# A change to a kernel

A Trainium2 kernel in Tile. Each change is traced through the code before it is run; then its result is given, and at the end why.

## The inputs

From the reference program:

~~~python
D_MODEL = 1024
BATCH = 1
SEQ = 2048
DEPTH = 2
D_MIX = D_MODEL
DN_HEADS = 4
DN_DK = 128
DN_DV = 128
DN_CONV = 4
DN_CHUNK = 64
DN_WIDTH = DN_HEADS * DN_DV
DN_KEY_WIDTH = DN_HEADS * DN_DK
GLA_HEADS = 4
GLA_DK = 64
GLA_DV = 128
GLA_GATE_RANK = 16
GLA_TAU = 16.0
GLA_CHUNK = 16
GLA_WIDTH = GLA_HEADS * GLA_DV
GLA_KEY_WIDTH = GLA_HEADS * GLA_DK
IN_SIZES = (DN_KEY_WIDTH, DN_KEY_WIDTH, DN_WIDTH,
            DN_WIDTH,
            DN_HEADS, DN_HEADS,
            GLA_KEY_WIDTH, GLA_KEY_WIDTH, GLA_WIDTH,
            GLA_WIDTH,
            GLA_GATE_RANK)
D_IN_PROJ = 3 * 512 + 512 + 4 + 4 + 256 + 256 + 512 + 512 + 16
DEEPNORM_ALPHA = (2.0 * DEPTH) ** 0.25
DEEPNORM_BETA = (8.0 * DEPTH) ** -0.25
NORM_EPS = 1e-6
kernel_name = "hymba_style_gdn_gla_deepnorm"
_drawn_inputs = setup_inputs
def setup_inputs(seed: int = 0) -> dict:
    key = jax.random.key(seed)
    ks = jax.random.split(key, 12)
    f32 = jnp.float32
    x = jax.random.normal(ks[0], (BATCH, SEQ, D_MODEL), f32)
    col_scale = jnp.concatenate([
        jnp.ones((2 * DN_KEY_WIDTH,), f32),
        jnp.full((DN_WIDTH,), DEEPNORM_BETA, f32),
        jnp.ones((DN_WIDTH + 2 * DN_HEADS + 2 * GLA_KEY_WIDTH,), f32),
        jnp.full((GLA_WIDTH,), DEEPNORM_BETA, f32),
        jnp.ones((GLA_WIDTH + GLA_GATE_RANK,), f32)])
    w_in = jax.random.normal(ks[1], (DEPTH, D_MODEL, D_IN_PROJ), f32) * (D_MODEL ** -0.5) * col_scale
    conv_w = jax.random.normal(ks[2], (DEPTH, DN_CONV, DN_KEY_WIDTH * 2 + DN_WIDTH), f32) * (DN_CONV ** -0.5)
    dn_a_log = jnp.log(jax.random.uniform(ks[3], (DEPTH, DN_HEADS), f32, 1.0, 16.0))
    dt = jnp.exp(jax.random.uniform(ks[4], (DEPTH, DN_HEADS), f32, math.log(1e-3), math.log(1e-1)))
    dn_dt_bias = dt + jnp.log(-jnp.expm1(-dt))
    gla_gate_w2 = jax.random.normal(ks[5], (DEPTH, GLA_GATE_RANK, GLA_KEY_WIDTH), f32) * (GLA_GATE_RANK ** -0.5)
    gla_gate_b = 0.1 * jax.random.normal(ks[6], (DEPTH, GLA_KEY_WIDTH), f32)
    dn_norm_g = 1.0 + 0.02 * jax.random.normal(ks[7], (DEPTH, DN_DV), f32)
    gla_norm_g = 1.0 + 0.02 * jax.random.normal(ks[8], (DEPTH, GLA_DV), f32)
    w_out = jax.random.normal(ks[9], (DEPTH, D_MIX, D_MODEL), f32) * (D_MIX ** -0.5) * DEEPNORM_BETA
    ln_g = 1.0 + 0.02 * jax.random.normal(ks[10], (DEPTH, D_MODEL), f32)
    ln_b = 0.02 * jax.random.normal(ks[11], (DEPTH, D_MODEL), f32)
    return {"x": x, "w_in": w_in, "conv_w": conv_w, "dn_a_log": dn_a_log,
            "dn_dt_bias": dn_dt_bias, "gla_gate_w2": gla_gate_w2, "gla_gate_b": gla_gate_b,
            "dn_norm_g": dn_norm_g, "gla_norm_g": gla_norm_g, "w_out": w_out,
            "ln_g": ln_g, "ln_b": ln_b}
def setup_inputs(seed=0):
    import zlib
    import numpy as np
    out = dict(_drawn_inputs(seed))
    spreads = {}
    factors = {'gla_gate_b': 5.837, 'dn_norm_g': 8.0, 'gla_norm_g': 8.0}
    for name, (base, spread) in spreads.items():
        noise = np.random.default_rng([zlib.crc32(name.encode()), seed]).standard_normal(out[name].shape)
        drawn = base * np.exp(spread * noise) if base else spread * noise
        out[name] = __import__('jax').numpy.asarray(drawn.astype(out[name].dtype))
    for name, factor in factors.items():
        out[name] = (out[name] * factor).astype(out[name].dtype)
    return out
~~~

## The kernel

This version passes the check below.

~~~python
import math
from contextlib import ExitStack
from functools import partial
import concourse.bass as bass
import concourse.tile as tile
from concourse import mybir
from concourse._compat import with_exitstack
F32 = mybir.dt.float32
F32R = mybir.dt.float32r
U8 = mybir.dt.uint8
AF = mybir.ActivationFunctionType
ALU = mybir.AluOpType
AX = mybir.AxisListType
PSUM = bass.MemoryType.PSUM
DRAM = bass.MemoryType.DRAM
P = 128
D = 1024
KT = D // P
BLK = 512
NC = BLK // P
HALF = 1024
NB = HALF // BLK
NCH = HALF // P
EPS = 1e-6
TAU = 16.0
Q0, K0, V0, Z0, B0, GQ0, GK0, GV0, GZ0, GR0 = 0, 512, 1024, 1536, 2048, 2056, 2312, 2568, 3080, 3592
SLOTS = {"xt": 4, "wh": 3, "wl": 3, "wr": 2, "oT": 10, "kT": 3, "kd": 3, "dec": 2, "U": 2, "Nn": 2, "lf": 2, "g4": 4,
         "qT": 2, "vb": 2, "raw": 2, "y": 3, "o": 2, "cc": 4, "ncc": 2, "sk": 2, "rk": 4, "sqq": 2, "ssd": 2, "rsd": 2,
         "ssq": 2, "rs": 2, "edec": 2, "bst": 2, "bmv": 2, "rst": 2, "nb": 2, "U32": 2}
BANKS = {"pj": 2, "tr": 3, "ch": 2, "mg": 1}
LEVELS_BLOCK = (64, 32, 16)
LEVELS_MASK = (8, 4, 2, 1)
@with_exitstack
def hymba_trunk(ctx: ExitStack, tc, x, w_in, conv_w, dn_a_log, dn_dt_bias, gla_gate_w2, gla_gate_b,
                dn_norm_g, gla_norm_g, w_out, ln_g, ln_b, out):
    nc = tc.nc
    depth = w_in.shape[0]
    seq = x.shape[1]
    n_half = seq // HALF
    alpha = (2.0 * 2) ** 0.25
    cp = ctx.enter_context(tc.tile_pool(name="cp", bufs=1))
    sb = ctx.enter_context(tc.tile_pool(name="sb", bufs=2))
    ps = ctx.enter_context(tc.tile_pool(name="ps", bufs=2, space=PSUM))
    dr = ctx.enter_context(tc.tile_pool(name="dr", bufs=2, space=DRAM))
    uid = [0]
    def T(shape, tag, dt=F32):
        uid[0] += 1
        return sb.tile(shape, dt, tag=tag, name=f"{tag}_{uid[0]}", bufs=SLOTS.get(tag, 1))
    def PS(shape, tag):
        uid[0] += 1
        return ps.tile(shape, F32, tag=tag, name=f"{tag}_{uid[0]}", bufs=BANKS[tag])
    def C(shape, name, dt=F32):
        return cp.tile(shape, dt, tag=name, name=name)
    def small(w, tag):
        return T([P, w], tag)
    ident = C([P, P], "ident")
    tri = C([P, P], "tri")
    strict = C([P, P], "strict")
    ones = C([P, P], "ones")
    nc.gpsimd.memset(ones, 1.0)
    nc.gpsimd.affine_select(out=ident, in_=ones, pattern=[[1, P]], base=0, channel_multiplier=-1,
                            compare_op=ALU.is_equal, fill=0.0)
    nc.gpsimd.affine_select(out=tri, in_=ones, pattern=[[1, P]], base=0, channel_multiplier=-1,
                            compare_op=ALU.is_ge, fill=0.0)
    nc.gpsimd.affine_select(out=strict, in_=ones, pattern=[[-1, P]], base=0, channel_multiplier=1,
                            compare_op=ALU.is_gt, fill=0.0)
    mhalf = C([P, 8], "mhalf")
    nc.gpsimd.memset(mhalf, -0.5)
    phalf = C([P, 8], "phalf")
    nc.gpsimd.memset(phalf, 0.5)
    m0 = C([P, P], "m0")
    nc.gpsimd.tensor_copy(m0, ident)
    nc.gpsimd.memset(m0[0:64, 64:128], 1.0)
    for r in (0, 64):
        nc.gpsimd.memset(m0[r:r + 32, r + 32:r + 64], 1.0)
    for r in (0, 32, 64, 96):
        nc.gpsimd.memset(m0[r:r + 16, r + 16:r + 32], 1.0)
    lmask = {}
    for s in LEVELS_MASK:
        n = 64 // s
        t1 = T([P, 64], "tmp")
        nc.gpsimd.affine_select(out=t1.rearrange("p (n s) -> p n s", s=s),
                                in_=ones[:, 0:64].rearrange("p (n s) -> p n s", s=s),
                                pattern=[[-2 * s, n], [0, s]], base=0, channel_multiplier=1,
                                compare_op=ALU.is_ge, fill=0.0)
        nc.gpsimd.affine_select(out=t1.rearrange("p (n s) -> p n s", s=s),
                                in_=t1.rearrange("p (n s) -> p n s", s=s),
                                pattern=[[2 * s, n], [0, s]], base=s - 1, channel_multiplier=-1,
                                compare_op=ALU.is_ge, fill=0.0)
        m = C([P, 64], f"lm{s}", U8)
        nc.gpsimd.tensor_copy(m, t1)
        lmask[s] = m
    oh8 = C([P, 8], "oh8")
    nc.gpsimd.affine_select(out=oh8, in_=ones[:, 0:8], pattern=[[-16, 8]], base=0, channel_multiplier=1,
                            compare_op=ALU.is_ge, fill=0.0)
    nc.gpsimd.affine_select(out=oh8, in_=oh8, pattern=[[16, 8]], base=15, channel_multiplier=-1,
                            compare_op=ALU.is_ge, fill=0.0)
    bd4 = C([P, 4], "bd4")
    nc.gpsimd.affine_select(out=bd4, in_=ones[:, 0:4], pattern=[[-32, 4]], base=0, channel_multiplier=1,
                            compare_op=ALU.is_ge, fill=0.0)
    nc.gpsimd.affine_select(out=bd4, in_=bd4, pattern=[[32, 4]], base=31, channel_multiplier=-1,
                            compare_op=ALU.is_ge, fill=0.0)
    tinit = C([P, 4, 32], "tinit")
    nc.gpsimd.memset(tinit, 0.0)
    for r in range(4):
        nc.vector.tensor_copy(tinit[:, r, :].rearrange("p (g r) -> p g r", r=4)[:, :, r], oh8)
    halo = C([P, 12, 3], "halo")
    qpad = [C([P, NC, 2, 64], f"qpad{i}") for i in range(2)]
    for t in qpad:
        nc.gpsimd.memset(t, 0.0)
    cw = C([P, 48], "cw")
    cwh = C([P, 48], "cwh")
    gd = C([P, 1], "gd")
    gg = C([P, 1], "gg")
    w2b = C([17, 256], "w2b")
    dtb = C([P, 4], "dtb")
    nega = C([P, 4], "nega")
    def bc(ap, n):
        return ap.unsqueeze(2).to_broadcast([ap.shape[0], ap.shape[1], n])
    def load_w(src, n_k, width_parts, k0=0):
        raw = T([P, n_k, sum(w for _, w in width_parts)], "wr")
        o = 0
        for c0, w in width_parts:
            nc.sync.dma_start(raw[:, :, o:o + w],
                              src[k0 * P:(k0 + n_k) * P, c0:c0 + w].rearrange("(k p) c -> p k c", p=P))
            o += w
        hi = T([P, n_k, o], "wh", F32R)
        nc.scalar.copy(hi, raw)
        lo = T([P, n_k, o], "wl", F32R)
        nc.vector.tensor_tensor(out=lo, in0=raw, in1=hi.bitcast(F32), op=ALU.subtract)
        return hi, lo
    def load_group(l, c0):
        return load_w(w_in[l], KT, [(c0, P)])
    later, anchor, tables = [], [], []
    def issue_after(ins, prev):
        tc.add_manual_dep(ins.ins, prev.ins.name,
                          mybir.DependencyInfo(mybir.DependencyClass.NoSync, mybir.DependencyReason.DATA),
                          reason="order")
    def run_later():
        while later:
            later.pop(0)()
    def proj_group(w, xtb):
        hi, lo = w
        xh, xl = xtb
        acc = PS([P, BLK], "pj")
        for k in range(KT):
            nc.tensor.matmul(acc, hi[:, k, :], xh[:, k, :], start=(k == 0), stop=False)
            nc.tensor.matmul(acc, hi[:, k, :], xl[:, k, :], start=False, stop=False)
        for k in range(KT):
            nc.tensor.matmul(acc, lo[:, k, :], xh[:, k, :], start=False, stop=(k == KT - 1))
        return acc
    def load_row(src, t):
        row = T([P, D], "g4")
        nc.sync.dma_start(row, src[t:t + P, :])
        return row
    def prep_xt(rows):
        hi = T([P, KT, BLK], "xt", F32R)
        lo = T([P, KT, BLK], "xt", F32R)
        for c in range(NC):
            row = rows[c]
            for kk in range(0, KT, 4):
                pt = PS([P, 4, P], "tr")
                for j in range(4):
                    nc.tensor.transpose(pt[:, j, :], row[:, (kk + j) * P:(kk + j + 1) * P], ident)
                h = hi[:, kk:kk + 4, c * P:(c + 1) * P]
                nc.scalar.copy(h, pt)
                nc.vector.tensor_tensor(out=lo[:, kk:kk + 4, c * P:(c + 1) * P], in0=pt,
                                        in1=h.bitcast(F32), op=ALU.subtract)
        return hi, lo
    def layer_params(l):
        nc.gpsimd.memset(halo, 0.0)
        cwr = T([48, P], "Tb")
        nc.sync.dma_start(cwr, conv_w[l].rearrange("k (g p) -> (k g) p", p=P))
        pt = PS([P, 48], "tr")
        nc.tensor.transpose(pt, cwr, ident[:48, :48])
        nc.vector.tensor_copy(cw, pt)
        nc.vector.tensor_scalar(out=cwh, in0=cw, scalar1=0.5, scalar2=None, op0=ALU.mult)
        nc.sync.dma_start(gd, dn_norm_g[l].rearrange("(p o) -> p o", o=1))
        nc.sync.dma_start(gg, gla_norm_g[l].rearrange("(p o) -> p o", o=1))
        nc.sync.dma_start(w2b[0:16, :], gla_gate_w2[l])
        nc.sync.dma_start(w2b[16:17, :], gla_gate_b[l].rearrange("(o e) -> o e", o=1))
        nc.sync.dma_start(dtb, dn_dt_bias[l].partition_broadcast(P))
        nc.sync.dma_start(nega, dn_a_log[l].partition_broadcast(P))
        nc.scalar.activation(nega, nega, AF.Exp)
        nc.vector.tensor_scalar(out=nega, in0=nega, scalar1=-1.0, scalar2=None, op0=ALU.mult)
    def load_v(l, p, with_small, between=lambda: None):
        parts = [(GV0 + 256 * p, 256)]
        if with_small:
            parts += [(B0, 8), (GR0, 16)]
        ws = []
        for k0, n in (((0, 3), (3, 3), (6, 2)) if with_small else ((0, 4), (4, 4))):
            h, lo = load_w(w_in[l], n, parts, k0)
            between()
            ws += [(h[:, i, :], lo[:, i, :]) for i in range(n)]
        return ws
    def proj_v(ws, xtb, b, sm):
        wd = ws[0][0].shape[-1]
        v = T([P, NC, 256], "g4")
        xh, xl = xtb
        for c in range(NC):
            acc = PS([P, BLK], "pj")[:, 0:wd]
            cs = slice(c * P, (c + 1) * P)
            for k in range(KT):
                nc.tensor.matmul(acc, xh[:, k, cs], ws[k][0], start=(k == 0), stop=False)
                nc.tensor.matmul(acc, xh[:, k, cs], ws[k][1], start=False, stop=False)
            for k in range(KT):
                nc.tensor.matmul(acc, xl[:, k, cs], ws[k][0], start=False, stop=(k == KT - 1))
            nc.scalar.copy(v[:, c, :], acc[:, 0:256])
            if wd > 256:
                nc.scalar.copy(sm[:, b * NC + c, :], acc[:, 256:280])
        return v
    def dn_gates(sm):
        W = NCH * 4
        v3 = lambda t: t.rearrange("p (c h) -> p c h", h=4)
        beta = small(W, "beta")
        tables.append(tc.keep_in_program_order(nc.scalar.preload_act_table_set("natural_log_exp_and_others")))
        issue_after(nc.scalar.activation(v3(beta), sm[:, :, 0:4], AF.Exp, scale=-1.0), tables[-1])
        nc.vector.tensor_scalar(out=beta, in0=beta, scalar1=1.0, scalar2=None, op0=ALU.add)
        nc.vector.reciprocal(beta, beta)
        g = small(W, "g")
        nc.vector.tensor_tensor(out=v3(g), in0=sm[:, :, 4:8],
                                in1=dtb.unsqueeze(1).to_broadcast([P, NCH, 4]), op=ALU.add)
        e = small(W, "ge")
        nc.scalar.activation(e, g, AF.Abs)
        nc.scalar.activation(e, e, AF.Exp, scale=-1.0)
        nc.scalar.activation(e, e, AF.Ln, bias=1.0)
        nc.vector.scalar_tensor_tensor(out=g, in0=g, scalar=0.0, in1=e, op0=ALU.max, op1=ALU.add)
        nc.vector.tensor_tensor(out=v3(g), in0=v3(g), in1=nega.unsqueeze(1).to_broadcast([P, NCH, 4]),
                                op=ALU.mult)
        pg = PS([P, 3, W], "ch")
        nc.tensor.matmul(pg[:, 0, :], tri, g, start=True, stop=True)
        nc.tensor.matmul(pg[:, 1, :], strict, g, start=True, stop=True)
        nc.tensor.matmul(pg[:, 2, :], ones, g, start=True, stop=True)
        eg = T([P, 4, W], "eg")
        nc.scalar.activation(eg[:, 0:3, :], pg, AF.Exp)
        nc.vector.tensor_scalar(out=eg[:, 3, :], in0=eg[:, 0, :], scalar1=-1.0, scalar2=None, op0=ALU.mult)
        gc = small(W, "gc")
        nc.vector.tensor_copy(gc, pg[:, 0, :])
        pr = PS([W, P], "ch")
        nc.tensor.matmul(pr, g, tri, start=True, stop=True)
        row = T([W, P], "Tb")
        nc.vector.tensor_copy(row, pr)
        grow = dr.tile([NCH, 4, P], F32, tag="gr", name=f"gr_{uid[0]}", bufs=2)
        nc.sync.dma_start(grow.rearrange("c h t -> (c h) t"), row)
        return (beta, eg), (gc, grow)
    def dn_decay(cums, n, decd):
        gc, grow = cums
        h, b = divmod(n, NB)
        d = T([P, NC, P], "dec")
        nc.sync.dma_start(d, grow[b * NC:(b + 1) * NC, h, :].unsqueeze(0).to_broadcast([P, NC, P]))
        for c in range(NC):
            i = (b * NC + c) * 4 + h
            r = nc.scalar.activation(d[:, c, :], d[:, c, :], AF.Relu, scale=-1.0, bias=gc[:, i:i + 1])
            if n == 0 and c == 0:
                issue_after(r, anchor[-1])
        nc.scalar.activation(d, d, AF.Exp, scale=-1.0)
        nc.gpsimd.affine_select(out=d, in_=d, pattern=[[0, NC], [1, P]], base=0, channel_multiplier=-1,
                                compare_op=ALU.is_ge, fill=0.0)
        nc.sync.dma_start(decd[n].rearrange("p (c t) -> p c t", c=NC), d)
    def gla_gates(sm, p, b):
        pt = PS([16, NC, P], "tr")
        for c in range(NC):
            nc.tensor.transpose(pt[:, c, :], sm[:, b * NC + c, 8:24], ident)
        grT = T([17, BLK], "y")
        nc.gpsimd.memset(grT, 1.0)
        nc.vector.tensor_copy(grT[0:16, :], pt.rearrange("p c t -> p (c t)"))
        pz = PS([P, BLK], "tr")
        nc.tensor.matmul(pz, w2b[:, p * P:(p + 1) * P], grT, start=True, stop=True)
        a = T([P, 515], "raw")[:, 0:BLK]
        nc.scalar.activation(a, pz, AF.Abs)
        issue_after(nc.scalar.activation(a, a, AF.Exp, scale=-1.0), tables[-1])
        nc.scalar.activation(a, a, AF.Ln, bias=1.0)
        nc.vector.scalar_tensor_tensor(out=a, in0=pz, scalar=0.0, in1=a, op0=ALU.min, op1=ALU.subtract)
        B = T([P, BLK], "lf")
        for c in range(NC):
            cs = slice(c * P, (c + 1) * P)
            nc.vector.tensor_tensor_scan(out=B[:, cs], data0=ones, data1=a[:, cs], initial=0.0,
                                         op0=ALU.mult, op1=ALU.add)
        return B
    def finish_head(o, gain):
        pt = PS([P, NC, P], "ch")
        for c in range(NC):
            tc.keep_in_program_order(nc.tensor.transpose(pt[:, c, :], o[:, c, :], ident))
        oT = T([P, BLK], "oT")
        nc.scalar.activation(oT, pt.rearrange("p c t -> p (c t)"), AF.Copy, scale=gain)
        return oT
    def gla_qk(pq, pk):
        qT = T([P, BLK], "qT")
        kT = T([P, BLK], "kT")
        nc.scalar.activation(qT, pq, AF.Copy, scale=0.125)
        nc.scalar.copy(kT, pk)
        return qT, kT
    def gla_block(p, qk, B, v, S):
        it = 1.0 / TAU
        qT, kT = qk
        B3 = B.rearrange("p (c t) -> p c t", c=NC)
        QE = T([P, BLK], "vb")
        EB = T([P, BLK], "y")
        anchor.append(nc.scalar.activation(EB, B, AF.Exp, scale=it))
        nc.vector.tensor_tensor(out=QE, in0=qT, in1=EB, op=ALU.mult)
        edec = small(NC, "edec")
        nc.vector.tensor_copy(edec, EB.rearrange("p (c t) -> p c t", c=NC)[:, :, P - 1])
        A = T([P, NC, 2, P], "g4")
        d0 = [PS([P, NC, P], "tr") for _ in range(2)]
        for h in range(2):
            r = slice(64 * h, 64 * h + 64)
            for c in range(NC):
                cs = slice(c * P, (c + 1) * P)
                nc.tensor.matmul(d0[h][:, c, :], kT[r, cs], qT[r, cs], start=True, stop=True)
        def level(s):
            n = BLK // (2 * s)
            w = T([P, 515], "raw")[:, 0:BLK]
            w3 = w.rearrange("p (n t) -> p n t", n=n)
            Bn = B.rearrange("p (n t) -> p n t", n=n)
            nc.vector.tensor_tensor(out=w3, in0=Bn, in1=Bn[:, :, s - 1:s].to_broadcast([P, n, 2 * s]),
                                    op=ALU.subtract)
            nc.scalar.activation(w3[:, :, 0:s], w3[:, :, 0:s], AF.Exp, scale=-it)
            nc.scalar.activation(w3[:, :, s:], w3[:, :, s:], AF.Exp, scale=it)
            lv = T([P, BLK], "y")
            l3 = lv.rearrange("p (n t) -> p n t", n=n)
            nc.vector.tensor_tensor(out=l3[:, :, 0:s], in0=w3[:, :, 0:s],
                                    in1=kT.rearrange("p (n t) -> p n t", n=n)[:, :, 0:s], op=ALU.mult)
            nc.vector.tensor_tensor(out=l3[:, :, s:], in0=w3[:, :, s:],
                                    in1=qT.rearrange("p (n t) -> p n t", n=n)[:, :, s:], op=ALU.mult)
            return lv
        for s in LEVELS_BLOCK:
            lv = level(s)
            for h in range(2):
                r = slice(64 * h, 64 * h + 64)
                for c in range(NC):
                    for j in range(0, P, 2 * s):
                        nc.tensor.matmul(d0[h][j:j + s, c, j + s:j + 2 * s],
                                         lv[r, c * P + j:c * P + j + s],
                                         lv[r, c * P + j + s:c * P + j + 2 * s], start=True, stop=True)
        run_later()
        for h in range(2):
            nc.vector.tensor_tensor(out=A[:, :, h, :], in0=d0[h], in1=m0.unsqueeze(1).to_broadcast([P, NC, P]),
                                    op=ALU.mult)
        for s in LEVELS_MASK:
            n = BLK // (2 * s)
            q3 = qT.rearrange("p (n t) -> p n t", n=n)[:, :, s:]
            Bn = B.rearrange("p (n t) -> p n t", n=n)
            w = T([P, 515], "raw")[:, 0:BLK]
            if s > 1:
                w3 = w.rearrange("p (n t) -> p n t", n=n)
                nc.vector.tensor_tensor(out=w3, in0=Bn, in1=Bn[:, :, s - 1:s].to_broadcast([P, n, 2 * s]),
                                        op=ALU.subtract)
                nc.scalar.activation(w3[:, :, 0:s], w3[:, :, 0:s], AF.Exp, scale=-it)
                nc.scalar.activation(w3[:, :, s:], w3[:, :, s:], AF.Exp, scale=it)
                e3 = w3[:, :, s:]
                nc.vector.tensor_tensor(out=w3[:, :, 0:s], in0=w3[:, :, 0:s],
                                        in1=kT.rearrange("p (n t) -> p n t", n=n)[:, :, 0:s], op=ALU.mult)
                left = w
            else:
                e3 = w[:, 0:n].unsqueeze(2)
                nc.vector.tensor_tensor(out=e3, in0=Bn[:, :, 1:2], in1=Bn[:, :, 0:1], op=ALU.subtract)
                nc.scalar.activation(e3, e3, AF.Exp, scale=it)
                left = kT
            qp = qpad[s in (8, 2)]
            for h in range(2):
                r = slice(64 * h, 64 * h + 64)
                dst = qp[r, :, h, :].rearrange("p c (n s) -> p c n s", s=s)
                c4 = lambda t: t[r].rearrange("p (c n) s -> p c n s", c=NC)
                nc.vector.tensor_tensor(out=dst, in0=c4(e3), in1=c4(q3), op=ALU.mult)
            pl = PS([P, NC, P], "tr")
            for c in range(NC):
                nc.tensor.matmul(pl[:, c, :], left[:, c * P:(c + 1) * P], qp[:, c].rearrange("p h i -> p (h i)"),
                                 start=True, stop=True)
            dst = A.rearrange("p c h (n t) -> p (c h) n t", t=2 * s)[:, :, :, s:]
            msk = lmask[s].rearrange("p (n s) -> p n s", s=s).unsqueeze(1).to_broadcast([P, 2 * NC, 64 // s, s])
            nc.vector.copy_predicated(dst, msk, pl.rearrange("p c (h n s) -> p (c h) n s", h=2, s=s))
        KE = T([P, 515], "raw")[:, 0:BLK]
        nc.vector.tensor_tensor(out=KE.rearrange("p (c t) -> p c t", c=NC),
                                in0=B3[:, :, P - 1:P].to_broadcast([P, NC, P]), in1=B3, op=ALU.subtract)
        nc.scalar.activation(KE, KE, AF.Exp, scale=it)
        nc.vector.tensor_tensor(out=KE, in0=KE, in1=kT, op=ALU.mult)
        pt = PS([P, NC, P], "tr")
        for c in range(NC):
            nc.tensor.transpose(pt[:, c, :], KE[:, c * P:(c + 1) * P], ident)
        kend = T([P, NC, P], "kd")
        nc.scalar.copy(kend, pt)
        os_ = [T([P, NC, P], "o") for _ in range(2)]
        ssq = small(2 * NC, "ssq")
        for c in range(NC):
            cs = slice(c * P, (c + 1) * P)
            pn = PS([P, P], "mg")
            for h in range(2):
                r = slice(64 * h, 64 * h + 64)
                po = PS([P, P], "ch")
                nc.tensor.matmul(po, A[:, c, h, :], v[:, c, h * P:(h + 1) * P], start=True, stop=False)
                nc.tensor.matmul(po, QE[r, cs], S[r, :], start=False, stop=True)
                nc.scalar.activation(T([P, P], "sq", mybir.dt.bfloat16), po, AF.Square, scale=P ** -0.5, accum_out=ssq[:, 2 * c + h:2 * c + h + 1])
                nc.vector.tensor_copy(os_[h][:, c, :], po)
                nc.tensor.matmul(pn[r, :], kend[:, c, r], v[:, c, h * P:(h + 1) * P], start=True, stop=True)
            nc.vector.scalar_tensor_tensor(out=S, in0=S, scalar=edec[:, c:c + 1], in1=pn, op0=ALU.mult, op1=ALU.add)
            s2 = ssq[:, 2 * c:2 * c + 2]
            nc.vector.tensor_scalar(out=s2, in0=s2, scalar1=EPS, scalar2=None, op0=ALU.add)
            nc.gpsimd.tensor_tensor(out=s2, in0=s2, in1=mhalf[:, 0:2], op=ALU.pow)
            for h in range(2):
                nc.scalar.activation(os_[h][:, c, :], os_[h][:, c, :], AF.Copy, scale=ssq[:, 2 * c + h:2 * c + h + 1])
        return [(os_[h], gg) for h in range(2)]
    def conv_silu(acc, grp, dst_tag, by_tanh=False):
        raw = T([P, 515], "raw")
        nc.gpsimd.tensor_copy(raw[:, 0:3], halo[:, grp, :])
        nc.scalar.copy(raw[:, 3:515], acc)
        nc.gpsimd.tensor_copy(halo[:, grp, :], raw[:, 512:515])
        w = cwh if by_tanh else cw
        y = T([P, BLK], "y")
        nc.scalar.activation(y, acc, AF.Copy, scale=w[:, 36 + grp:37 + grp])
        for k in (2, 1, 0):
            nc.vector.scalar_tensor_tensor(out=y, in0=raw[:, k:k + BLK], scalar=w[:, 12 * k + grp:12 * k + grp + 1],
                                           in1=y, op0=ALU.mult, op1=ALU.add)
        dst = T([P, BLK], dst_tag)
        if by_tanh:
            nc.scalar.activation(dst, y, AF.Tanh)
            nc.vector.scalar_tensor_tensor(out=dst, in0=dst, scalar=1.0, in1=y, op0=ALU.add, op1=ALU.mult)
        else:
            nc.scalar.activation(dst, y, AF.Silu)
        return dst
    def transpose4(src):
        pt = PS([P, NC, P], "tr")
        for c in range(NC):
            nc.tensor.transpose(pt[:, c, :], src[:, c * P:(c + 1) * P], ident)
        return pt
    def sumsq4(pt, dst):
        for c in range(NC):
            nc.scalar.activation(T([P, P], "sq", mybir.dt.bfloat16), pt[:, c, :], AF.Square, accum_out=dst[:, c:c + 1])
    def diag4(Nb):
        return bass.AP(Nb.tensor, Nb.offset, [Nb.ap[0], (4 * 32 + 4, 8), (32, 4), (1, 4)])
    def dn_cols(gates, h, b):
        beta, eg = gates
        hs = lambda t: t.rearrange("p (c h) -> p c h", h=4)[:, b * NC:(b + 1) * NC, h]
        return hs(beta), eg.rearrange("p f (c h) -> p f c h", h=4)[:, :, b * NC:(b + 1) * NC, h]
    def dn_keys(l, h, b, wk, xtb, gates, decd):
        beta, eg = dn_cols(gates, h, b)
        dec = T([P, NC, P], "dec")
        nc.sync.dma_start(dec, decd[h * NB + b].rearrange("p (c t) -> p c t", c=NC))
        kT = conv_silu(proj_group(wk, xtb), 4 + h, "kT", h == 0 and b == 0)
        pt = transpose4(kT)
        sk = small(NC, "sk")
        sumsq4(pt, sk)
        nc.vector.tensor_scalar(out=sk, in0=sk, scalar1=EPS, scalar2=None, op0=ALU.add)
        kd = T([P, NC, P], "kd")
        nc.vector.tensor_tensor(out=kd, in0=pt, in1=bc(eg[:, 1], P), op=ALU.mult)
        cc = small(NC, "cc")
        nc.vector.reciprocal(cc, sk)
        nc.vector.tensor_tensor(out=cc, in0=cc, in1=beta, op=ALU.mult)
        ncc = small(NC, "ncc")
        nc.vector.tensor_scalar(out=ncc, in0=cc, scalar1=-1.0, scalar2=None, op0=ALU.mult)
        rk = small(NC, "rk")
        nc.gpsimd.tensor_tensor(out=rk, in0=sk, in1=phalf[:, 0:NC], op=ALU.pow)
        pk = PS([P, NC, P], "tr")
        for c in range(NC):
            ks = kT[:, c * P:(c + 1) * P]
            nc.tensor.matmul(pk[:, c, :], ks, ks, start=True, stop=True)
        Nn = T([P, NC, P], "Nn")
        for c in range(NC):
            nc.vector.scalar_tensor_tensor(out=Nn[:, c, :], in0=pk[:, c, :], scalar=ncc[:, c:c + 1], in1=dec[:, c, :],
                                           op0=ALU.mult, op1=ALU.mult)
        Nd = T([P, NC, 32], "Nd")
        for r in range(4):
            rs_ = slice(32 * r, 32 * r + 32)
            if r % 2:
                nc.vector.tensor_copy(Nd[rs_], Nn[rs_, :, rs_])
            else:
                nc.scalar.copy(Nd[rs_], Nn[rs_, :, rs_])
        nd = dr.tile([NC, P, 32], F32, tag="nd", name=f"nd_{l}_{h}_{b}_{uid[0]}", bufs=3)
        nc.sync.dma_start(nd.rearrange("c p i -> p c i"), Nd)
        Nb = T([P, 32, 32], "g4")
        nc.sync.dma_start(Nb, nd.rearrange("c (r j) i -> (c r) (j i)", r=4).unsqueeze(0).to_broadcast([8, 16, 1024]))
        V = T([P, 8, 4, 4], "V")
        nc.vector.tensor_copy(V, diag4(Nb))
        nc.gpsimd.memset(V.rearrange("p n j i -> p n (j i)")[:, :, 0:16:5], 1.0)
        t8 = T([P, 8, 2], "t8")
        def axpy(dst, a, m, w):
            nc.vector.tensor_tensor(out=t8[:, :, 0:w], in0=a, in1=m, op=ALU.mult)
            nc.vector.tensor_tensor(out=dst, in0=dst, in1=t8[:, :, 0:w], op=ALU.add)
        axpy(V[:, :, 0, 2:3], V[:, :, 0, 1:2], V[:, :, 1, 2:3], 1)
        axpy(V[:, :, 0, 3:4], V[:, :, 0, 1:2], V[:, :, 1, 3:4], 1)
        axpy(V[:, :, 0:2, 3], V[:, :, 0:2, 2], V[:, :, 2, 3:4].to_broadcast([P, 8, 2]), 2)
        Tb = T([P, 4, 32], "Tb")
        NbT = Nb.rearrange("p j i -> p i j")
        for n in range(8):
            w, t4 = 4 * n, tinit[:, :, 4 * n:4 * n + 4]
            if n:
                tmp = T([P, 16 * 32], "tmp")[:, 0:16 * w].rearrange("p (c i j) -> p c i j", c=4, i=4)
                nc.vector.tensor_tensor(out=tmp, in0=Tb[:, :, 0:w].unsqueeze(2).to_broadcast([P, 4, 4, w]),
                                        in1=NbT[:, w:w + 4, 0:w].unsqueeze(1).to_broadcast([P, 4, 4, w]), op=ALU.mult)
                R = T([P, 4, 4], "R")
                nc.vector.tensor_reduce(R, tmp, axis=AX.X, op=ALU.add)
                nc.vector.tensor_tensor(out=R, in0=R, in1=t4, op=ALU.add)
            else:
                R = t4
            t2 = T([P, 16 * 32], "tmp")[:, 0:64].rearrange("p (c i j) -> p c i j", c=4, i=4)
            nc.vector.tensor_tensor(out=t2, in0=R.unsqueeze(2).to_broadcast([P, 4, 4, 4]),
                                    in1=V[:, n].rearrange("p j i -> p i j").unsqueeze(1).to_broadcast([P, 4, 4, 4]),
                                    op=ALU.mult)
            nc.vector.tensor_reduce(Tb[:, :, w:w + 4], t2, axis=AX.X, op=ALU.add)
        ud = dr.tile([NC, 4, 8, 4, 32], F32, tag="ud", name=f"ud_{l}_{h}_{b}_{uid[0]}", bufs=3)
        nc.sync.dma_start(ud.rearrange("c r g s i -> g (c r) (s i)"), Tb)
        U32 = T([P, NC, 32], "U32")
        nc.sync.dma_start(U32, ud.rearrange("c r g s i -> (r g s) c i"))
        return kT, kd, dec, cc, rk, Nn, U32
    def dn_merge(keys):
        kT, kd, dec, cc, rk, Nn, U32 = keys
        U = T([P, NC, P], "U")
        nc.vector.tensor_tensor(out=U.rearrange("p c (r i) -> p c r i", r=4),
                                in0=U32.unsqueeze(2).to_broadcast([P, NC, 4, 32]),
                                in1=bd4.unsqueeze(1).unsqueeze(3).to_broadcast([P, NC, 4, 32]), op=ALU.mult)
        T32 = T([P, NC, 32], "Nd")
        T64 = T([64, NC, 64], "T64")
        nc.gpsimd.memset(T64[0:32, :, 32:64], 0.0)
        nc.vector.transpose(T32.rearrange("p c i -> p (c i)"), U32.rearrange("p c i -> p (c i)"))
        nc.vector.tensor_copy(T64[0:32, :, 0:32], T32[0:32])
        nc.scalar.copy(T64[32:64, :, 32:64], T32[32:64])
        py = PS([P, NC, 32], "mg")
        for c in range(NC):
            for a in (0, 64):
                nc.tensor.matmul(py[a + 32:a + 64, c, :], Nn[a:a + 32, c, a + 32:a + 64], T32[a:a + 32, c, :],
                                 start=True, stop=True)
        Y = T([P, NC, 64], "Y")[:, :, 0:32]
        nc.scalar.copy(Y[32:64], py[32:64])
        nc.vector.tensor_copy(Y[96:128], py[96:128])
        pz = PS([P, NC, 32], "mg")
        for c in range(NC):
            for a in (0, 64):
                nc.tensor.matmul(pz[a:a + 32, c, :], Y[a + 32:a + 64, c, :], U32[a + 32:a + 64, c, :],
                                 start=True, stop=True)
            nc.tensor.matmul(pz[32:64, c, :], U32[32:64, c, :], Y[32:64, c, :], start=True, stop=True)
        nc.vector.tensor_copy(U[0:32, :, 32:64], pz[0:32])
        nc.scalar.copy(T64[32:64, :, 0:32], pz[32:64])
        nc.vector.tensor_copy(U[64:96, :, 96:128], pz[64:96])
        py = PS([P, NC, 64], "mg")
        for c in range(NC):
            nc.tensor.matmul(py[64:128, c, :], Nn[0:64, c, 64:128], T64[:, c, :], start=True, stop=True)
        Y2 = T([P, NC, 64], "Y")
        nc.scalar.copy(Y2[64:128], py[64:128])
        pz = PS([64, NC, 64], "mg")
        for c in range(NC):
            nc.tensor.matmul(pz[:, c, :], Y2[64:128, c, :], U[64:128, c, 64:128], start=True, stop=True)
        nc.scalar.copy(U[0:64, :, 64:128], pz)
        return U
    def dn_rest(h, b, wv, wq, xtb, gates, keys, S):
        kT, kd, dec, cc, rk = keys[0:5]
        _, eg = dn_cols(gates, h, b)
        pt = transpose4(conv_silu(proj_group(wv, xtb), 8 + h, "y"))
        vb = T([P, NC, P], "vb")
        nc.vector.tensor_tensor(out=vb, in0=pt, in1=bc(rk, P), op=ALU.mult)
        qT = conv_silu(proj_group(wq, xtb), h, "qT")
        pa = PS([P, NC, P], "tr")
        for c in range(NC):
            cs = slice(c * P, (c + 1) * P)
            nc.tensor.matmul(pa[:, c, :], kT[:, cs], qT[:, cs], start=True, stop=True)
        at = T([P, NC, P], "at")
        nc.vector.tensor_tensor(out=at, in0=pa, in1=dec, op=ALU.mult)
        sq_ = small(NC, "sqq")
        sumsq4(transpose4(qT), sq_)
        nc.vector.tensor_scalar(out=sq_, in0=sq_, scalar1=128.0 * EPS, scalar2=128.0 * EPS * EPS,
                                op0=ALU.mult, op1=ALU.add)
        U = dn_merge(keys)
        o = T([P, NC, P], "o")
        ssq = small(NC, "ssd")
        def scale_o(c):
            tc.keep_in_program_order(
                nc.scalar.activation(o[:, c, :], o[:, c, :], AF.Copy, scale=ssq[:, c:c + 1]))
        for c in range(NC):
            cs = slice(c * P, (c + 1) * P)
            p1 = PS([P, 2, P], "ch")
            nc.tensor.matmul(p1[:, 0, :], kT[:, cs], S, start=True, stop=True)
            nc.tensor.matmul(p1[:, 1, :], qT[:, cs], S, start=True, stop=True)
            rr = T([P, P], "rr")
            nc.vector.scalar_tensor_tensor(out=rr, in0=p1[:, 0, :], scalar=eg[:, 3, c:c + 1], in1=vb[:, c, :],
                                           op0=ALU.mult, op1=ALU.add)
            qs = T([P, P], "qs")
            nc.scalar.activation(qs, p1[:, 1, :], AF.Copy, scale=eg[:, 0, c:c + 1])
            p2 = PS([P, P], "ch")
            nc.tensor.matmul(p2, U[:, c, :], rr, start=True, stop=True)
            vn = T([P, P], "vn")
            nc.vector.tensor_scalar(out=vn, in0=p2, scalar1=cc[:, c:c + 1], scalar2=None, op0=ALU.mult)
            if c:
                scale_o(c - 1)
            p3 = PS([P, 2, P], "ch")
            nc.tensor.matmul(p3[:, 0, :], kd[:, c, :], vn, start=True, stop=True)
            nc.tensor.matmul(p3[:, 1, :], at[:, c, :], vn, start=True, stop=True)
            if c == 0:
                run_later()
            nc.vector.scalar_tensor_tensor(out=S, in0=S, scalar=eg[:, 2, c:c + 1], in1=p3[:, 0, :],
                                           op0=ALU.mult, op1=ALU.add)
            nc.vector.tensor_tensor(out=o[:, c, :], in0=qs, in1=p3[:, 1, :], op=ALU.add)
            nc.scalar.activation(T([P, P], "sq", mybir.dt.bfloat16), o[:, c, :], AF.Square, scale=P ** -0.5,
                                 accum_out=ssq[:, c:c + 1])
            s1 = ssq[:, c:c + 1]
            nc.vector.tensor_tensor(out=s1, in0=s1, in1=sq_[:, c:c + 1], op=ALU.add)
            nc.gpsimd.tensor_tensor(out=s1, in0=s1, in1=mhalf[:, 0:1], op=ALU.pow)
        scale_o(NC - 1)
        return o, gd
    def gate(w, xtb, get, by_tanh=False):
        acc = proj_group(w, xtb)
        oT = get()
        y = T([P, BLK], "y")
        if by_tanh:
            nc.scalar.activation(y, acc, AF.Tanh, scale=0.5)
            nc.vector.scalar_tensor_tensor(out=y, in0=y, scalar=1.0, in1=acc, op0=ALU.add, op1=ALU.mult)
            nc.vector.scalar_tensor_tensor(out=oT, in0=oT, scalar=0.5, in1=y, op0=ALU.mult, op1=ALU.mult)
        else:
            nc.scalar.activation(y, acc, AF.Silu)
            nc.vector.tensor_tensor(out=oT, in0=oT, in1=y, op=ALU.mult)
    def load_wo(l, n):
        hi = T([P, KT, BLK], "xt", F32R)
        lo = T([P, KT, BLK], "xt", F32R)
        for k in range(0, KT, 2):
            ks = slice(k, k + 2)
            raw = T([P, 2, BLK], "g4")
            nc.sync.dma_start(raw, w_out[l][k * P:(k + 2) * P, n * BLK:(n + 1) * BLK]
                              .rearrange("(k p) c -> p k c", p=P))
            nc.scalar.copy(hi[:, ks, :], raw)
            nc.vector.tensor_tensor(out=lo[:, ks, :], in0=raw, in1=hi[:, ks, :].bitcast(F32), op=ALU.subtract)
        return hi, lo
    def split_o(c, oTs, og):
        b, cs = c // NC, slice((c % NC) * P, (c % NC + 1) * P)
        oh = T([P, KT, P], "wh", F32R)
        ol = T([P, KT, P], "wl", F32R)
        gl = T([P, 4, P], "o")
        nc.sync.dma_start(gl, og[b][:, :, cs].rearrange("h p t -> p h t"))
        parts = [(slice(e, e + 1), oTs[e][b][:, cs].unsqueeze(1)) for e in range(4)] + [(slice(4, 8), gl)]
        for ks, src in parts:
            nc.scalar.copy(oh[:, ks, :], src)
            nc.vector.tensor_tensor(out=ol[:, ks, :], in0=src, in1=oh[:, ks, :].bitcast(F32), op=ALU.subtract)
        return oh, ol
    def out_half(o2, wo, n, y, st):
        (oh, ol), (wh, wl) = o2, wo
        acc = PS([P, BLK], "pj")
        for k in range(KT):
            nc.tensor.matmul(acc, oh[:, k, :], wh[:, k, :], start=(k == 0), stop=False)
            nc.tensor.matmul(acc, oh[:, k, :], wl[:, k, :], start=False, stop=False)
        for k in range(KT):
            nc.tensor.matmul(acc, ol[:, k, :], wh[:, k, :], start=False, stop=(k == KT - 1))
        nc.vector.scalar_tensor_tensor(out=y, in0=y, scalar=alpha, in1=acc, op0=ALU.mult, op1=ALU.add)
        nc.vector.bn_stats(st[:, n, :], y)
    def norm_rows(ys, st, lng, lnb, dst):
        mv = T([P, 2], "bmv")
        nc.vector.bn_aggr(mv, st)
        rst = small(1, "rst")
        nc.vector.tensor_scalar(out=rst, in0=mv[:, 1:2], scalar1=EPS, scalar2=None, op0=ALU.add)
        nc.gpsimd.tensor_tensor(out=rst, in0=rst, in1=mhalf[:, 0:1], op=ALU.pow)
        for n, y in enumerate(ys):
            nc.vector.scalar_tensor_tensor(out=y, in0=y, scalar=mv[:, 0:1], in1=lng[n], op0=ALU.subtract, op1=ALU.mult)
        for n, y in enumerate(ys):
            cs = slice(n * BLK, (n + 1) * BLK)
            nc.vector.scalar_tensor_tensor(out=y, in0=y, scalar=rst, in1=lnb[n], op0=ALU.mult, op1=ALU.add)
            nc.sync.dma_start(dst[:, cs], y)
    def out_proj(l, so, do, src, dst, oTs, og, wo, last):
        lng, lnb = [], []
        for dst_, src_, tag in ((lng, ln_g[l], "dec"), (lnb, ln_b[l], "Nn")):
            for n in range(2):
                t = T([P, BLK], tag)
                nc.sync.dma_start(t, src_[n * BLK:(n + 1) * BLK].partition_broadcast(P))
                dst_.append(t)
        for c0 in range(0, NCH, 2):
            cks = (c0, c0 + 1)
            o2, ys, sts = {}, {}, {}
            order = [(c, n) for c in cks for n in range(2)] if c0 < NCH - 2 or last else [(c, n) for n in range(2) for c in cks]
            for c, n in order:
                if n == 0:
                    ys[c] = [T([P, BLK], t) for t in ("kT", "kd")]
                    for i in range(2):
                        nc.sync.dma_start(ys[c][i], src[so + c * P:so + (c + 1) * P, i * BLK:(i + 1) * BLK])
                    o2[c] = split_o(c, oTs, og)
                    sts[c] = T([P, 2, 6], "bst")
                out_half(o2[c], wo[n], n, ys[c][n], sts[c])
                if n == 1:
                    norm_rows(ys[c], sts[c], lng, lnb, dst[do + c * P:do + (c + 1) * P, :])
    cur = x[0]
    for l in range(depth):
        if l == depth - 1:
            nxt = out[0]
        else:
            nxt = [dr.tile([HALF, D], F32, tag=f"xs{i}", name=f"xs_{l}_{i}", bufs=1) for i in range(n_half)]
        Sg, Sd = [], []
        for p in range(2):
            s = T([P, P], f"Sg{p}")
            nc.gpsimd.memset(s, 0.0)
            Sg.append(s)
        for h in range(4):
            s = T([P, P], f"Sd{h}")
            nc.gpsimd.memset(s, 0.0)
            Sd.append(s)
        for hf in range(n_half):
            t0 = hf * HALF
            src, so = (cur, t0) if not isinstance(cur, list) else (cur[hf], 0)
            dst, do = (nxt, t0) if not isinstance(nxt, list) else (nxt[hf], 0)
            sm = T([P, NCH, 24], "sm")
            og = [dr.tile([4, P, BLK], F32, tag=f"og{b}", name=f"og_{l}_{hf}_{b}", bufs=2) for b in range(NB)]
            oTs = [[None] * NB for _ in range(4)]
            keys, wk = {}, {}
            def keys_of(n):
                h, b = divmod(n, NB)
                if h < 4:
                    if b == 0:
                        wk[h] = load_group(l, K0 + P * h)
                    keys[n] = dn_keys(l, h, b, wk[h], xt[b], gates, decd)
            xt, vt, lfs, qk, wqk, og_t = [], {}, {}, {}, {}, {}
            def gla_load(p, b):
                lfs[p, b] = gla_gates(sm, p, b)
                if b == 0:
                    wqk[p] = load_group(l, GQ0 + P * p), load_group(l, GK0 + P * p)
                qk[p, b] = gla_qk(*(proj_group(w, xt[b]) for w in wqk[p]))
            def gla(p, b):
                outs = gla_block(p, qk[p, b], lfs[p, b], vt[p, b], Sg[p])
                og_t[p, b] = [None, None]
                def finish(h):
                    og_t[p, b][h] = finish_head(*outs[h])
                later.extend([lambda: finish(0), lambda: finish(1)])
            rows = [load_row(src, so)]
            wv0 = load_v(l, 0, True)
            rows += [load_row(src, so + c * P) for c in range(1, NC)]
            for b in range(NB):
                if b:
                    rows = [load_row(src, so + b * BLK + c * P) for c in range(NC)]
                xt.append(prep_xt(rows))
                if b == 0 and hf == 0:
                    layer_params(l)
                vt[0, b] = proj_v(wv0, xt[b], b, sm)
            decd = dr.tile([4 * NB, P, BLK], F32, tag="decd", name=f"decd_{l}_{hf}", bufs=2)
            gates, cums = dn_gates(sm)
            gla_load(0, 0)
            gla(0, 0)
            gla_load(0, 1)
            wv1 = load_v(l, 1, False)
            vt[1, 0] = proj_v(wv1, xt[0], 0, sm)
            for n in range(4):
                dn_decay(cums, n, decd)
            gla(0, 1)
            vt[1, 1] = proj_v(wv1, xt[1], 1, sm)
            gla_load(1, 0)
            gla(1, 0)
            gla_load(1, 1)
            for n in range(4, 4 * NB):
                dn_decay(cums, n, decd)
            keys_of(0)
            def gla_gate(e):
                w = load_group(l, GZ0 + P * e)
                for b in range(NB):
                    get = lambda: og_t[e // 2, b][e % 2]
                    gate(w, xt[b], get, e == 0)
                    nc.sync.dma_start(og[b][e], get())
            def dn_gate(hs, bs=range(NB)):
                for b in bs:
                    for h in hs:
                        if (h, "z") not in wk:
                            wk[h, "z"] = load_group(l, Z0 + P * h)
                        gate(wk[h, "z"], xt[b], lambda: oTs[h][b])
            gla_gate(0)
            gla(1, 1)
            gates_at = {0: (gla_gate, 1), 1: (gla_gate, 2), 2: (gla_gate, 3), 3: (dn_gate, [0]), 5: (dn_gate, [1])}
            def dn_finish(h, b, t):
                oTs[h][b] = finish_head(*t)
            for h in range(4):
                for b in range(NB):
                    n = h * NB + b
                    keys_of(n + 1)
                    if b == 0:
                        wv = load_group(l, V0 + P * h)
                        wq = load_group(l, Q0 + P * h)
                    later.append(partial(dn_finish, h, b, dn_rest(h, b, wv, wq, xt[b], gates, keys.pop(n), Sd[h])))
                    if n in gates_at:
                        f, a = gates_at[n]
                        f(a)
            dn_gate([2, 3], [0])
            dn_gate([2], [1])
            run_later()
            dn_gate([3], [1])
            wo = [load_wo(l, n) for n in range(2)]
            out_proj(l, so, do, src, dst, oTs, og, wo, l == depth - 1 and hf == n_half - 1)
        cur = nxt
_INS = ["x", "w_in", "conv_w", "dn_a_log", "dn_dt_bias", "gla_gate_w2", "gla_gate_b", "dn_norm_g", "gla_norm_g",
        "w_out", "ln_g", "ln_b"]
def kernel(**inputs):
    import numpy as _np
    import concourse.bacc as _bacc
    import concourse.tile as _tile
    from concourse import mybir as _mybir
    from concourse.bass_utils import run_bass_kernel_spmd as _run
    nc = _bacc.Bacc("TRN2", target_bir_lowering=False, num_devices=1)
    arrays, args = {}, []
    for name in _INS:
        a = _np.ascontiguousarray(inputs[name])
        arrays[f"in_{name}_dram"] = a
        args.append(nc.dram_tensor(f"in_{name}_dram", a.shape, _mybir.dt.from_np(a.dtype), kind="ExternalInput").ap())
    args.append(nc.dram_tensor("out_0_dram", inputs["x"].shape, F32, kind="ExternalOutput").ap())
    with _tile.TileContext(nc) as tc:
        hymba_trunk(tc, *args)
    r = _run(nc, [arrays], core_ids=[0])
    return r.results[0]["out_0_dram"]
~~~

## The check

Each version is built for the chip and then run in the instruction-level simulator with its race detector on. The run must end, and the outputs must be finite and agree with the reference within bounds. A version can fail by a data race, a semaphore race, a deadlock, NaN or inf, wrong values, a read of memory that it has not written, or a refusal by the build. The simulator fills memory that was never written with NaN and refuses most reads of bytes that still belong to an earlier tile. Tile gives a tile its slot at its first write; tiles of one tag take their slots in the order in which the code first writes them, while other ready work may be reordered; a deadlock over slots is found when the kernel is built.

## Change 1, to the kernel above

~~~diff
--- before.py
+++ after.py
@@ -68,13 +68,10 @@
     nc.gpsimd.memset(mhalf, -0.5)
     phalf = C([P, 8], "phalf")
     nc.gpsimd.memset(phalf, 0.5)
-    m0 = C([P, P], "m0")
-    nc.gpsimd.tensor_copy(m0, ident)
-    nc.gpsimd.memset(m0[0:64, 64:128], 1.0)
-    for r in (0, 64):
-        nc.gpsimd.memset(m0[r:r + 32, r + 32:r + 64], 1.0)
-    for r in (0, 32, 64, 96):
-        nc.gpsimd.memset(m0[r:r + 16, r + 16:r + 32], 1.0)
+    m0 = C([P, 32], "m0")
+    for r in range(0, P, 32):
+        nc.gpsimd.tensor_copy(m0[r:r + 32], ident[r:r + 32, r:r + 32])
+        nc.gpsimd.memset(m0[r:r + 16, 16:32], 1.0)
     lmask = {}
     for s in LEVELS_MASK:
         n = 64 // s
@@ -87,8 +84,9 @@
                                 in_=t1.rearrange("p (n s) -> p n s", s=s),
                                 pattern=[[2 * s, n], [0, s]], base=s - 1, channel_multiplier=-1,
                                 compare_op=ALU.is_ge, fill=0.0)
-        m = C([P, 64], f"lm{s}", U8)
-        nc.gpsimd.tensor_copy(m, t1)
+        m = C([P, 16], f"lm{s}", U8)
+        for r in range(0, P, 32):
+            nc.gpsimd.tensor_copy(m[r:r + 32], t1[r:r + 32, r // 2:r // 2 + 16])
         lmask[s] = m
     oh8 = C([P, 8], "oh8")
     nc.gpsimd.affine_select(out=oh8, in_=ones[:, 0:8], pattern=[[-16, 8]], base=0, channel_multiplier=1,
@@ -301,12 +299,15 @@
         edec = small(NC, "edec")
         nc.vector.tensor_copy(edec, EB.rearrange("p (c t) -> p c t", c=NC)[:, :, P - 1])
         A = T([P, NC, 2, P], "g4")
-        d0 = [PS([P, NC, P], "tr") for _ in range(2)]
-        for h in range(2):
-            r = slice(64 * h, 64 * h + 64)
-            for c in range(NC):
-                cs = slice(c * P, (c + 1) * P)
-                nc.tensor.matmul(d0[h][:, c, :], kT[r, cs], qT[r, cs], start=True, stop=True)
+        nc.gpsimd.memset(A, 0.0)
+        banks = [PS([P, BLK], "tr") for _ in range(2)]
+        d32 = [t[:, 0:256].rearrange("p (k c i) -> p k c i", k=2, c=NC) for t in banks]
+        d64 = [t[0:64, 256:512].rearrange("p (c i) -> p c i", c=NC) for t in banks]
+        for c in range(NC):
+            for h in range(2):
+                for j in range(0, P, 32):
+                    r, cs = slice(64 * h, 64 * h + 64), slice(c * P + j, c * P + j + 32)
+                    nc.tensor.matmul(d32[h][j:j + 32, 0, c, :], kT[r, cs], qT[r, cs], start=True, stop=True)
         def level(s):
             n = BLK // (2 * s)
             w = T([P, 515], "raw")[:, 0:BLK]
@@ -325,16 +326,24 @@
             return lv
         for s in LEVELS_BLOCK:
             lv = level(s)
+            for c in range(NC):
+                for h in range(2):
+                    r = slice(64 * h, 64 * h + 64)
+                    for j in range(0, P, 2 * s):
+                        dst = (d64[h][:, c, :] if s == 64 else d32[h][j:j + s, 1, c, :] if s == 32
+                               else d32[h][j:j + s, 0, c, s:])
+                        nc.tensor.matmul(dst, lv[r, c * P + j:c * P + j + s], lv[r, c * P + j + s:c * P + j + 2 * s],
+                                         start=True, stop=True)
             for h in range(2):
-                r = slice(64 * h, 64 * h + 64)
-                for c in range(NC):
-                    for j in range(0, P, 2 * s):
-                        nc.tensor.matmul(d0[h][j:j + s, c, j + s:j + 2 * s],
-                                         lv[r, c * P + j:c * P + j + s],
-                                         lv[r, c * P + j + s:c * P + j + 2 * s], start=True, stop=True)
+                if s == 64:
+                    nc.scalar.copy(A[0:64, :, h, 64:128], d64[h])
+                elif s == 32:
+                    for j in (0, 64):
+                        nc.scalar.copy(A[j:j + 32, :, h, j + 32:j + 64], d32[h][j:j + 32, 1])
         run_later()
+        Ad = T([P, NC, 2, 32], "Y")
         for h in range(2):
-            nc.vector.tensor_tensor(out=A[:, :, h, :], in0=d0[h], in1=m0.unsqueeze(1).to_broadcast([P, NC, P]),
+            nc.vector.tensor_tensor(out=Ad[:, :, h, :], in0=d32[h][:, 0], in1=m0.unsqueeze(1).to_broadcast([P, NC, 32]),
                                     op=ALU.mult)
         for s in LEVELS_MASK:
             n = BLK // (2 * s)
@@ -362,13 +371,17 @@
                 dst = qp[r, :, h, :].rearrange("p c (n s) -> p c n s", s=s)
                 c4 = lambda t: t[r].rearrange("p (c n) s -> p c n s", c=NC)
                 nc.vector.tensor_tensor(out=dst, in0=c4(e3), in1=c4(q3), op=ALU.mult)
-            pl = PS([P, NC, P], "tr")
+            pl = PS([P, NC, 2, 16], "tr")
             for c in range(NC):
-                nc.tensor.matmul(pl[:, c, :], left[:, c * P:(c + 1) * P], qp[:, c].rearrange("p h i -> p (h i)"),
-                                 start=True, stop=True)
-            dst = A.rearrange("p c h (n t) -> p (c h) n t", t=2 * s)[:, :, :, s:]
-            msk = lmask[s].rearrange("p (n s) -> p n s", s=s).unsqueeze(1).to_broadcast([P, 2 * NC, 64 // s, s])
-            nc.vector.copy_predicated(dst, msk, pl.rearrange("p c (h n s) -> p (c h) n s", h=2, s=s))
+                for j in range(0, P, 32):
+                    nc.tensor.matmul(pl[j:j + 32, c, :, :], left[:, c * P + j:c * P + j + 32],
+                                     qp[:, c, :, j // 2:j // 2 + 16], start=True, stop=True)
+            dst = Ad.rearrange("p c h (n t) -> p (c h) n t", t=2 * s)[:, :, :, s:]
+            msk = lmask[s].rearrange("p (n s) -> p n s", s=s).unsqueeze(1).to_broadcast([P, 2 * NC, 16 // s, s])
+            nc.vector.copy_predicated(dst, msk, pl.rearrange("p c h (n s) -> p (c h) n s", s=s))
+        for j in range(0, P, 32):
+            copy = nc.vector.tensor_copy if j % 64 else nc.scalar.copy
+            copy(A[j:j + 32, :, :, j:j + 32], Ad[j:j + 32])
         KE = T([P, 515], "raw")[:, 0:BLK]
         nc.vector.tensor_tensor(out=KE.rearrange("p (c t) -> p c t", c=NC),
                                 in0=B3[:, :, P - 1:P].to_broadcast([P, NC, P]), in1=B3, op=ALU.subtract)
~~~

### Trace

1. Hunks in order.
- H1: `m0` shrinks to [128, 32], built per 32-row block from `ident`, plus ones at rows r..r+16, columns 16:32.
- H2: `lmask[s]` shrinks to [128, 16] U8, copied from `t1[r:r+32, r//2:r//2+16]`.
- H3: `A` ("g4") gets a GpSimd memset. Two "tr" banks are viewed as `d32` (columns 0:256) and `d64` (partitions 0:64, columns 256:512). Diagonal 32×32 matmuls are added.
- H4: level matmuls reorder to c, h, j. ScalarE copies PSUM to `A` for s=64 and s=32. New `Ad` [128, 4, 2, 32] uses tag "Y".
- H5: `pl` becomes [128, 4, 2, 16] with four matmuls per c. The predicated copy goes into `Ad`, then `Ad` is copied to the diagonal blocks of `A`.

2. H1 values. For r=32, `m0[32:64]` = `ident[32:64, 32:64]`, a 32×32 identity, then `m0[32:48, 16:32]` = 1. The old mask had `m0[r:r+16, r+16:r+32]`, which is the same region in local columns. Input and output start at the same partition, one of 0, 32, 64, 96. All 128 rows are written. Both operands are in SBUF, so GpSimd may take them.

3. H2 values. `t1[p, n*s+i]` is 1 when 2sn ≤ p ≤ 2sn+s−1, so row p has its ones at columns [n·s, n·s+s) with n = p/(2s). For p in r..r+31, n·s runs from r/2 to r/2+16−s, inside the slice r//2 : r//2+16.
- s=8, p=37: n=2, columns 16..23, local 0..7.
- s=1, p=126: n=63, column 63, local 15.

The slice holds every one of the old mask.

4. H3 memset. The removed ones of `m0` and the full-width multiply used to write all of `A`. Does any part stay unwritten? `nc.gpsimd.memset(A, 0.0)` writes all 4 KiB per partition first, so the blocks below the diagonal read 0. The later ScalarE and VectorE writes to `A` are tracked after it. The memset moves the first write of `A`, and so its "g4" slot claim, earlier. The tag has 4 slots.
- `gla(0,0)`: `vt[0,0]`, `vt[0,1]` and `A` make three.
- `gla(0,1)`: `vt[0,1]`, `vt[1,0]` and `A` make three.
- `gla(1,1)`: `vt[1,1]`, `Nb` of `keys_of(0)` and `A` make three.

No other "g4" tile is created between `A = T(...)` and the old first write, so the order within the tag is unchanged.

5. H3 matmuls. `d32` is 2×4×32 = 256 fp32 columns and `d64` is 4×64 = 256, together one 2 KiB bank per h. With c=0, h=0, j=0: lhsT `kT[0:64, 0:32]` (K=64, M=32), output partitions 0:32, columns 0:32. With c=3, h=1, j=96: `kT[64:128, 480:512]`, output partitions 96:128, columns 96:128 of bank 1. Row starts are 0 or 64 and column starts are multiples of 32, as the Trainium skill, "TensorE: Matmul & The Clock Gate", requires.

The loop now alternates h=0 (rows 0:64) and h=1 (rows 64:128). Do two row tiles write one bank? The Trainium skill, "PSUM — Partial Sum Buffer", warns that different row tiles must not share a bank at once. `banks[0]` is written only with `r` = 0:64 and `banks[1]` only with 64:128. They are two live tiles, hence two banks, and `d32[h]`/`d64[h]` indexing by the same h closes the question.

6. H4 level outputs, each with `start=True, stop=True`.
- s=64, j=0: M=64, N=64 into partitions 0:64, columns 256+64c.
- s=32, j=0 and 64: M=32, N=32 into `d32[h][j:j+32, 1, c]`, columns 128+32c.
- s=16, j=0, 32, 64, 96: M=16, N=16 into `d32[h][j:j+16, 0, c, 16:]`, overwriting the raw product there.

Does `start=True` destroy neighbours? It clears written-bits over bank × quadrant and leaves the data, and nothing accumulates here. The diagonal products therefore survive.

7. H4 copies. `A[0:64, :, h, 64:128]` reads `d64[h]`, fully written for c=0..3. `d32[h][j:j+32, 1]` is read only at j=0 and 64, the partitions that were written. Partitions 32:64 and 96:128 of k=1, and partitions 64:128 of columns 256:512, are never written and never read.

These ScalarE reads sit between TensorE writes of the next level into the same bank. Both sides access the same tile `banks[h]` through views, and Tile serialises same-bank pairs of two engines within one tensor. The s=32 matmuls wait for the s=64 copy, and the s=16 matmuls wait for the s=32 copies. No cycle forms: each copy depends only on earlier matmuls and on the memset of `A`. `level(s)` uses ScalarE for Exp on SBUF only.

8. H4 `Ad`. `d32[h][:, 0]` is [128, 4, 32], fully written in step 5. It is the single PSUM input, with `m0` broadcast from SBUF. `Ad` is 256 fp32 per partition, 1 KiB. The existing "Y" tiles are [128, 4, 64], also 1 KiB, so the slot does not grow. "Y" has one slot. `Ad` is released after the four diagonal copies, inside `gla_block`. All four `gla` calls of a half come before the first `dn_merge`, and the previous half's `Y2` was released by its `pz` matmuls. No holder waits on a later tile. SBUF shrinks overall through `m0` and the masks.

9. "tr" banks: 3 slots. `banks` hold two until the `Ad` multiplies, and `pl` takes the third or a freed one. `run_later` uses "ch". The count never exceeds three.

10. H5 matmuls. `left[:, cP+j : cP+j+32]` has K=128 and M=32. The rhs `qp[:, c, :, j//2:j//2+16]` is [128, 2, 16], with element steps inside the partition. The output `pl[j:j+32, c]` is 32 contiguous columns. All use the full row range, so only column tiles differ.

`qp[r, c, h, :]` holds compacted right-half queries at column n·s+i for token 2sn+s+i. Tokens j..j+31 map to columns j/2..j/2+15; for j=96 that is 48..63, in bounds. The off-head halves of `qpad` keep their zeros. `pl` is written for every j and c, 128 columns in total.

11. H5 predicated copy. `dst` is [128, 8, 16/s, s], since 32/(2s) = 16/s. The mask and the `pl` view have the same shape. For s=8, p=37 (local row 5): mask columns 0..7 map to `Ad` columns 8..15, the tokens 40..47, which matches the old result. All operands start at partition 0.

The final copies put `Ad[j:j+32]` [32, 4, 2, 32] into `A[j:j+32, :, :, j:j+32]`, on ScalarE for j=0 and 64 and on VectorE for j=32 and 96. Each has one input on the same partitions as its output. The regions are disjoint from step 7's blocks.

12. Coverage of the upper triangle. The 64 block and the two 32 blocks come from step 7. Inside each diagonal block, the 16 level and the diagonal pass through `m0`, and levels 8, 4, 2, 1 come through the masks. Every entry equals its old value, computed in fp32.

13. Weighing. No step reached a failure. The riskiest new access is the ScalarE read of `d64[h]` and `d32[h][j:j+32, 1]` between TensorE writes to the same bank. It is closed by both views deriving from one tile, `banks = [PS([P, BLK], "tr") ...]`, with one row tile per bank. Next come the single "Y" slot and the [2, 16] strided rhs, both of which held up. The forecast is a pass.

Verdict before the run: it passes the check (chance of passing: 82 in 100).

### Result

The version passed the check.

## Why change 1 passed

A near version failed with a data race:

~~~text
PsumBankConflict: PSUM bank conflict (core 0): PE WRITE(tr_89_673) and the earlier PE WRITE(tr_89_673) both use PSUM bank 0, partitions 0-31, and nothing orders them: the earlier instruction is PE instruction #319 and engine PE is only synchronized with PE instructions through #314. PSUM collision: two Tensor Engine matmuls from different row tiles (stationary operands at SBUF partitions 0 and 64, tiling mode 64x32) write the same PSUM bank quadrant (partitions 0-31 and 0-31) without ordering. The PE array runs different row tiles of one tiling mode concurrently; on trn2 this is NRT error 1004 (PSUM_COLLISION) at 4 or more fp32 columns per matmul and silently wrong sums at 1-2 columns.
[cut]
~~~

From that version to this one:

~~~diff
--- before.py
+++ after.py
@@ -301,11 +301,12 @@
         A = T([P, NC, 2, P], "g4")
         nc.gpsimd.memset(A, 0.0)
-        d64 = PS([64, NC, 2, 64], "tr")
-        d32 = PS([P, 2, NC, 2, 32], "tr")
+        banks = [PS([P, BLK], "tr") for _ in range(2)]
+        d32 = [t[:, 0:256].rearrange("p (k c i) -> p k c i", k=2, c=NC) for t in banks]
+        d64 = [t[0:64, 256:512].rearrange("p (c i) -> p c i", c=NC) for t in banks]
         for c in range(NC):
             for h in range(2):
                 for j in range(0, P, 32):
                     r, cs = slice(64 * h, 64 * h + 64), slice(c * P + j, c * P + j + 32)
-                    nc.tensor.matmul(d32[j:j + 32, 0, c, h, :], kT[r, cs], qT[r, cs], start=True, stop=True)
+                    nc.tensor.matmul(d32[h][j:j + 32, 0, c, :], kT[r, cs], qT[r, cs], start=True, stop=True)
         def level(s):
             n = BLK // (2 * s)
@@ -330,17 +331,19 @@
                     r = slice(64 * h, 64 * h + 64)
                     for j in range(0, P, 2 * s):
-                        dst = (d64[:, c, h, :] if s == 64 else d32[j:j + s, 1, c, h, :] if s == 32
-                               else d32[j:j + s, 0, c, h, s:])
+                        dst = (d64[h][:, c, :] if s == 64 else d32[h][j:j + s, 1, c, :] if s == 32
+                               else d32[h][j:j + s, 0, c, s:])
                         nc.tensor.matmul(dst, lv[r, c * P + j:c * P + j + s], lv[r, c * P + j + s:c * P + j + 2 * s],
                                          start=True, stop=True)
-            if s == 64:
-                nc.scalar.copy(A[0:64, :, :, 64:128], d64)
-            elif s == 32:
-                for j in (0, 64):
-                    nc.scalar.copy(A[j:j + 32, :, :, j + 32:j + 64], d32[j:j + 32, 1])
+            for h in range(2):
+                if s == 64:
+                    nc.scalar.copy(A[0:64, :, h, 64:128], d64[h])
+                elif s == 32:
+                    for j in (0, 64):
+                        nc.scalar.copy(A[j:j + 32, :, h, j + 32:j + 64], d32[h][j:j + 32, 1])
         run_later()
         Ad = T([P, NC, 2, 32], "Y")
-        nc.vector.tensor_tensor(out=Ad.rearrange("p c h i -> p (c h) i"), in0=d32[:, 0].rearrange("p c h i -> p (c h) i"),
-                                in1=m0.unsqueeze(1).to_broadcast([P, 2 * NC, 32]), op=ALU.mult)
+        for h in range(2):
+            nc.vector.tensor_tensor(out=Ad[:, :, h, :], in0=d32[h][:, 0], in1=m0.unsqueeze(1).to_broadcast([P, NC, 32]),
+                                    op=ALU.mult)
         for s in LEVELS_MASK:
             n = BLK // (2 * s)
~~~

The place most likely to break was the TensorE loop that alternates heads: `r` is 0:64 for h=0 and 64:128 for h=1, so neighbouring matmuls use different row tiles. The deciding rule stands in the Trainium skill, "PSUM — Partial Sum Buffer": different row tiles may not access one bank at the same time. The message states the same rule per bank quadrant.

The near version held both heads in one tile, `d32 = PS([P, 2, NC, 2, 32], "tr")`, 512 fp32 columns, one bank. Its writes `d32[j:j + 32, 0, c, h, :]` at j=0 went to partitions 0-31 from `kT[0:64]` and from `kT[64:128]`. That fits the message: operands at partitions 0 and 64, mode 64x32, partitions 0-31. #319 and the later write are likely the h=0 and h=1 diagonal matmuls. With 32 columns per matmul, the message gives error 1004 on trn2.

The line that keeps this version right is `banks = [PS([P, BLK], "tr") for _ in range(2)]`, with `d32[h]` and `d64[h]` indexed by the h that picks `r`. The `pl` matmuls use all 128 rows, so only column tiles differ there. The near version's `d64[:, c, h, :]` also mixed both heads in one tile; no run shows that conflict (not run), and this version splits it too.

The trace in hindsight. Step 5 decided it: `banks[0]` is written only with rows 0:64 and `banks[1]` only with rows 64:128. Step 7's conclusion of no cycle held; the slot of `A` is taken at the memset, on which the step already makes the copies depend. Step 4 counted "g4" for three of the four `gla` calls and skipped `gla(1,0)`, which holds `vt[1,0]`, `vt[1,1]` and `A`, also three. The pass settles, in the build and simulator only, the single "Y" slot, the strided rhs of `pl`, and the ScalarE reads between TensorE writes. No chip run is shown.

To carry over. When a change repacks PSUM outputs of matmuls whose stationary operands start at different partitions (here K=64 at 0 and 64), check that no two row tiles of one tiling mode write the same PSUM bank quadrant without ordering (here each has a PSUM tile of its own); disjoint columns in that quadrant do not separate them.
